# A change to a kernel

A Trainium2 kernel in Tile for eight cores. Each change is traced through the code before it is run; then its result is given, and at the end why.

## The inputs

From the reference program:

~~~python
D_MODEL = 1024
BATCH = 1
SEQ = 256
DEPTH = 2
HEAD_DIM = 64
HY_WIDTH = D_MODEL // 2
HY_ORDER = 2
HY_FILT_HIDDEN = 64
HY_POS_BANDS = 16
HY_EMB = 1 + 2 * HY_POS_BANDS
HY_FAST_DECAY_PCT = 0.3
HY_SLOW_DECAY_PCT = 1.5
HY_DECAY_TARGET = 1e-2
WINDOWS = (128, 512, 2048)
DILATIONS = (1, 4, 16)
N_GROUPS = 3
HEADS_PER_GROUP = 4
N_ATT_HEADS = N_GROUPS * HEADS_PER_GROUP
ATT_WIDTH = N_ATT_HEADS * HEAD_DIM
ATT_OUT = HEADS_PER_GROUP * HEAD_DIM
REL_BUCKETS = 32
REL_MAX_DISTANCE = 1024
D_FF = (8 * D_MODEL // 3) // 128 * 128
N_BRANCH = 2
IN_WIDTH = 3 * HY_WIDTH + 3 * ATT_WIDTH
EPS = 1e-6
NEG = -1e30
kernel_name = "hybrid_hyena_dilated_attn_macaron"
_first_inputs = setup_float32
_narrow_inputs = setup_float32
~~~

## The kernel

This version passes the check below.

~~~python
import math
import numpy as np
import concourse.bass as bass
from concourse import mybir
A3 = ("core_a", "core_b", "hbm")
BF = mybir.dt.bfloat16
F16 = mybir.dt.float16
F32 = mybir.dt.float32
AF = mybir.ActivationFunctionType
OP = mybir.AluOpType
AX = mybir.AxisListType
EPS = 1e-6
NEG = -1e30
LAG = 3
FILL = (4, 6, 3)
ASC = 2.0 ** -6
GSC = 2.0 ** -5
def input_shard_spec():
    return {
        "ffn1_w_gate": (None, None, A3), "ffn1_w_up": (None, None, A3), "ffn1_w_down": (None, A3, None),
        "ffn2_w_gate": (None, None, A3), "ffn2_w_up": (None, None, A3), "ffn2_w_down": (None, A3, None),
        "w_hy_proj": (None, None, A3), "w_at_proj": (None, None, A3), "w_out": (None, None, A3),
    }
def _perm():
    return np.concatenate([np.arange(0, 256, 2), np.arange(1, 256, 2)])
def _bucket(rel):
    rel = np.asarray(rel)
    n = np.abs(rel)
    nf = np.maximum(n, 1).astype(np.float32)
    large = 8 + (np.log(nf / np.float32(8)) / np.float32(math.log(128.0)) * np.float32(8)).astype(np.int32)
    large = np.minimum(large, 15)
    return np.where(rel > 0, 16, 0) + np.where(n < 8, n, large)
def _constants():
    tok = _perm()
    t = np.linspace(0.0, 1.0, 256, dtype=np.float32)
    w = np.float32(2.0 * math.pi / 256) * np.arange(256, dtype=np.float32)
    f = np.linspace(1e-4, 15, 16, dtype=np.float32)
    z = np.concatenate([t[:, None], np.cos(f[None] * w[:, None]), -np.sin(f[None] * w[:, None])], axis=1)
    zT = np.ascontiguousarray(z[tok].T.astype(np.float32))
    deltas = np.abs(np.linspace(math.log(1e-2) / 1.5, math.log(1e-2) / 0.3, 512, dtype=np.float32))
    dec = np.exp(-t[:, None].astype(np.float64) * deltas[None])
    dec2 = np.stack([dec, dec], 1)
    dec2[0, 1] = 0.0
    dec2 = dec2[tok].reshape(2, 128, 2, 512).transpose(1, 0, 2, 3)
    th = np.pi * (2 * np.arange(256)[None, :] + 1) * tok[:, None] / 512.0
    c, s = np.cos(th), -np.sin(th)
    fw = np.stack([c[:, :128], c[:, 128:], s[:, :128], s[:, 128:]], 1)
    fwd = fw.reshape(2, 128, 4, 128).transpose(1, 0, 2, 3)
    inv = fw.transpose(2, 1, 0)
    oh = np.zeros((33, 5, 256), np.float32)
    for ci, (g, sh) in enumerate([(0, -1), (0, 0), (0, 1), (1, 0), (2, 0)]):
        for u in range(255):
            d = 2 * (u - 127) + sh
            ok = abs(d) <= 64 if g == 0 else (d % (4 if g == 1 else 16) == 0)
            if ok:
                oh[int(_bucket(d)), ci, u] = 1.0
            else:
                oh[32, ci, u] = 1.0
        oh[32, ci, 255] = 1.0
    eye = np.eye(128, dtype=np.float32)
    up = np.zeros((128, 128), np.float32)
    dn = np.zeros((128, 128), np.float32)
    for i in range(127):
        up[i, i + 1] = 1.0
        dn[i + 1, i] = 1.0
    msk = np.zeros((64, 6, 8), np.float32)
    for i, j in enumerate((2, 4, 1, 3, 5)):
        for c in range(8):
            msk[j * 8 + c, i, c] = 1.0
    return dict(msk=msk.astype(np.float16), zT=zT, dec=np.ascontiguousarray(dec2.astype(np.float16)),
                fwd=np.ascontiguousarray(fwd.astype(np.float16)), inv=np.ascontiguousarray(inv.astype(np.float16)),
                oh=np.ascontiguousarray(oh.reshape(33, 1280)).astype(np.float16),
                eye=np.ascontiguousarray(np.stack([eye, up, dn], 1)).astype(np.float16))
def kernel(tc, ins, outs):
    nc = tc.nc
    out = outs[0]
    pid = nc.partition_id()
    par = pid % 2
    omp = (pid + 1) % 2
    hd = pid // 2
    cst = {k: nc.inline_tensor(v, name="cst_" + k) for k, v in _constants().items()}
    V, S, G, T, SY = nc.vector, nc.scalar, nc.gpsimd, nc.tensor, nc.sync
    with tc.sbuf_pool(name="pers", bufs=1) as P, tc.sbuf_pool(name="work", bufs=2) as W, \
            tc.psum_pool(name="ps", bufs=8) as PSP, tc.tile_pool(name="dr", bufs=1, space=bass.MemoryType.DRAM) as DR:
        su_cm = tc.sbuf_pool(name="setup", bufs=1)
        SU = su_cm.__enter__()
        def ps(shape, dt=F32):
            return PSP.tile(shape, dt, name="ps", tag="ps")
        loads = []
        deferring = [False]
        def load(out, in_, lag=LAG):
            if deferring[0]:
                queue.append(lambda: load_now(out, in_, lag))
            else:
                load_now(out, in_, lag)
        def load_now(out, in_, lag):
            ins_ = pin(SY.dma_start(out=out, in_=in_))
            if lag == 6:
                return
            if len(loads) >= lag:
                tc.add_manual_dep(ins_.ins, loads[-lag].name,
                                  mybir.DependencyInfo(mybir.DependencyClass.Sync, mybir.DependencyReason.DATA), reason="pace")
            loads.append(ins_.ins)
        queue = []
        def flush(n, after=None):
            first = True
            for _ in range(min(n, len(queue))):
                queue.pop(0)()
                if first and after is not None:
                    tc.add_manual_dep(loads[-1], after.ins.name,
                                      mybir.DependencyInfo(mybir.DependencyClass.Sync, mybir.DependencyReason.DATA), reason="pace")
                first = False
        def pin(i):
            return tc.keep_in_program_order(i)
        S.preload_act_table_set("silu_and_others")
        nhalf = P.tile([128, 1], F32, name="nhalf")
        pin(V.memset(nhalf[:], -0.5))
        ones = P.tile([128, 512], BF, name="ones")
        V.memset(ones[:], 1.0)
        pw = ps([128, 512])
        for n in range(8):
            T.matmul(pw[:], ones[:, 0:128], ones[:], start=True, stop=True)
        def RSQ(o, i):
            G.tensor_tensor(o, i, nhalf[:].to_broadcast(list(i.shape)), OP.pow)
        xt = SU.tile([128, 2, 1024], BF, name="xt")
        xo = SU.tile([128, 2, 128], BF, name="xo")
        xsrc = ins["x"][0].rearrange("(i b) f -> i b f", b=2)
        for b in range(2):
            SY.dma_start(out=xt[:, b], in_=xsrc[:, b])
        eyes = P.tile([128, 3, 128], F16, name="eyes")
        SY.dma_start(out=eyes[:], in_=cst["eye"][:])
        eye, sup, sdn = eyes[:, 0, :], eyes[:, 1, :], eyes[:, 2, :]
        FW = {}
        for l in range(2):
            for n in ("ffn1", "ffn2"):
                if (n, l) == ("ffn2", 1):
                    FW[n, l] = FW["ffn1", 0]
                    continue
                FW[n, l] = (P.tile([128, 8, 2, 336], BF, name=f"{n}gu{l}"), P.tile([128, 2, 1024], BF, name=f"{n}da{l}"),
                            P.tile([80, 1024], BF, name=f"{n}db{l}"))
        rowsa = SU.tile([16, 128], BF, name="rowsa")
        SY.dma_start(out=rowsa[:], in_=ins["ffn1_norm"].rearrange("l (k p) -> (l k) p", p=128))
        zT = SU.tile([33, 256], F32, name="zT")
        load(zT[:], cst["zT"][:])
        w1b = SU.tile([33, 2, 64], BF, name="w1b")
        load(w1b[:], ins["hy_filt_w1"].rearrange("l k h -> k l h"), 6)
        w2b = SU.tile([128, 64], BF, name="w2b")
        load(w2b[:], ins["hy_filt_w2"].rearrange("l k h -> (l k) h"), 6)
        load(FW["ffn1", 0][0][:, :, 0, :], ins["ffn1_w_gate"][0].rearrange("(k p) f -> p k f", p=128))
        fb = SU.tile([128, 2], BF, name="fb")
        load(fb[:, 0:1], ins["hy_filt_b1"].rearrange("l (h o) -> (l h) o", o=1), 6)
        load(fb[:, 1:2], ins["hy_filt_b2"].rearrange("l (h o) -> (l h) o", o=1), 6)
        oh = SU.tile([33, 1280], F16, name="oh")
        load(oh[:], cst["oh"][:], 6)
        tab = SU.tile([33, 3], BF, name="tab")
        V.memset(tab[32:33, :], NEG)
        load(tab[0:32, :], ins["rel_bias"].rearrange("r (g h) -> r g h", h=4)[:, :, bass.ds(hd, 1)], 6)
        w3b = SU.tile([128, 4, 64], BF, name="w3b")
        load(w3b[:], ins["hy_filt_w3"].rearrange("l k (q c) -> (l k) q c", q=4)[:, :, bass.ds(pid * 64, 64)], 6)
        dec = SU.tile([128, 4, 64], F16, name="dec")
        load(dec[:], cst["dec"].rearrange("p b d c -> p (b d) c")[:, :, bass.ds(pid * 64, 64)], 6)
        load(FW["ffn1", 0][0][:, :, 1, :], ins["ffn1_w_up"][0].rearrange("(k p) f -> p k f", p=128))
        rows = SU.tile([64, 128], BF, name="rows")
        V.memset(rows[:], 0.0)
        rowix = {}
        r = 0
        for n in ("ffn1_norm", "mix_norm", "ffn2_norm"):
            SY.dma_start(out=rows[r:r + 16, :], in_=ins[n].rearrange("l (k p) -> (l k) p", p=128))
            for l in range(2):
                rowix[n, l] = r + 8 * l
            r += 16
        def load_gu(n, l, split):
            gu = FW[n, l][0]
            for j, w in enumerate(("gate", "up")):
                src = ins[f"{n}_w_{w}"][l].rearrange("(k p) f -> p k f", p=128)
                st = 8 // split
                for q in range(split):
                    load(gu[:, q * st:(q + 1) * st, j, :], src[:, q * st:(q + 1) * st])
        def load_d(n, l, split):
            gu, da, db = FW[n, l]
            d = ins[f"{n}_w_down"][l]
            if split == 1:
                load(da[:], d[0:256, :].rearrange("(j p) f -> p j f", p=128))
            else:
                for j in range(2):
                    load(da[:, j], d[j * 128:(j + 1) * 128, :])
            load(db[:], d[256:336, :])
        wi = [P.tile([128, 8, 768], BF, name=f"wi{l}") for l in range(2)]
        wgt = [P.tile([128, 8, 256], BF, name=f"wgt{l}") for l in range(2)]
        why = [P.tile([64, 8, 128], BF, name=f"why{l}") for l in range(2)]
        wat = [P.tile([64, 4, 128], BF, name=f"wat{l}") for l in range(2)]
        wo = [P.tile([128, 8, 128], BF, name=f"wo{l}") for l in range(2)]
        def load_wi(l, idx):
            src = ins["w_in"][l].rearrange("(k p) f -> p k f", p=128)
            cols = []
            for t in (0, 1, 2):
                cols.append((t * 512, pid * 64))
            for (t, g) in ((1, 0), (2, 0), (0, 0), (0, 1), (0, 2), (1, 1), (1, 2), (2, 1), (2, 2)):
                cols.append((1536 + t * 768 + g * 256, hd * 64))
            for i in idx:
                base, dyn = cols[i]
                load(wi[l][:, :, i * 64:(i + 1) * 64], src[:, :, base:base + 512 if i < 3 else base + 256][:, :, bass.ds(dyn, 64)])
        def load_wg(l, ts=(0, 1)):
            gsrc = ins["w_gate"][l].rearrange("(k p) f -> p k f", p=128)
            for t in ts:
                for q in range(2):
                    load(wgt[l][:, q * 4:q * 4 + 4, t * 128:(t + 1) * 128],
                         gsrc[:, q * 4:q * 4 + 4, t * 1024:(t + 1) * 1024][:, :, bass.ds(pid * 128, 128)])
        def load_wp(l):
            load(wat[l][:], ins["w_at_proj"][l].rearrange("(c p) f -> p c f", p=64))
            load(why[l][:], ins["w_hy_proj"][l].rearrange("(c p) f -> p c f", p=64))
            src = ins["w_out"][l].rearrange("(k p) f -> p k f", p=128)
            for q in range(2):
                load(wo[l][:, q * 4:q * 4 + 4], src[:, q * 4:q * 4 + 4])
        rowix["bg", 0] = r
        SY.dma_start(out=rows[r:r + 4, :], in_=ins["b_gate"].rearrange("l (t f) -> (l t) f", t=2)[:, bass.ds(pid * 128, 128)])
        r += 4
        for n in ("q_norm", "k_norm"):
            rowix[n] = r
            SY.dma_start(out=rows[r:r + 2, 0:64], in_=ins[n][:, :])
            r += 2
        SY.dma_start(out=xo[:], in_=xsrc[:, :, bass.ds(pid * 128, 128)])
        msk = SU.tile([64, 6], F16, name="msk")
        SY.dma_start(out=msk[:], in_=cst["msk"][:, :, bass.ds(pid, 1)].rearrange("p j o -> p (j o)"))
        load_d("ffn1", 0, 1)
        crow = SU.tile([1, 22, 64], BF, name="crow")
        cbrow = P.tile([1, 6, 64], BF, name="cbrow")
        load(crow[:, 0:18, :], ins["hy_conv_w"].rearrange("l a (t c) -> (l a t) c", t=3).unsqueeze(0)[:, :, bass.ds(pid * 64, 64)], 6)
        load(crow[:, 18:22, :], ins["hy_skip"].rearrange("l o c -> (l o) c").unsqueeze(0)[:, :, bass.ds(pid * 64, 64)], 6)
        load(cbrow[:], ins["hy_conv_b"].rearrange("l (t c) -> (l t) c", t=3).unsqueeze(0)[:, :, bass.ds(pid * 64, 64)], 6)
        fwd = P.tile([128, 2, 4, 128], F16, name="fwd")
        load(fwd[:], cst["fwd"][:])
        load_wi(0, (3, 4, 0, 1, 2, 5, 6, 7, 8, 9, 10, 11))
        inv = P.tile([128, 4, 256], F16, name="inv")
        onesd = P.tile([128, 1], BF, name="onesd")
        V.memset(onesd[:], 1.0 / 1024)
        eyeb = P.tile([128, 128], BF, name="eyeb")
        V.tensor_copy(eyeb[:], eye)
        RS = 0.5 / ASC
        NS = 42
        xg = {i: P.tile([128, 2, 8, 128], F16, name=f"xg{i}") for i in range(1, 4)}
        xg[4], xg[5] = xg[1], xg[2]
        ssg = {i: P.tile([128, 2, 8], F32, name=f"ssg{i}") for i in range(1, 6)}
        a2 = {}
        for i in range(4):
            a2[i] = P.tile([128, 2, 8, 128], F16, name=f"a2{i}") if i < 2 else a2[i - 2]
        hyr = P.tile([64, 8, 256], F16, name="hyr")
        atr = P.tile([64, 8, 128], F16, name="atr")
        yg = P.tile([128, 2, 8, 128], F16, name="yg")
        og = xg[3][:].bitcast(BF)
        shared = [t[:] for t in [xg[1], xg[2], xg[3]] + list(ssg.values()) + [a2[0], a2[1], hyr, atr, yg]]
        cc_cm = tc.collective(replica_groups=[list(range(8))], shared_outs=shared, sems=NS)
        cc = cc_cm.__enter__()
        nsem = [0]
        def bcast(dst, src, acq, **kw):
            s = cc.sems[nsem[0]]
            nsem[0] += 1
            inc = cc.remote_dma_broadcast_einops(dst, src, remote_sem=s, **kw)
            cc.wait_inc(s, inc, acquire=[acq])
        gt = P.tile([128, 2, 4, 256], F16, name="gt")
        hT = SU.tile([128, 2, 8, 128], F16, name="hT")
        h0s = []
        for b in range(2):
            ss = SU.tile([128, 1], F32, name="ss0", bufs=2)
            S.activation(gt[:, b].bitcast(BF).rearrange("p r f -> p (r f)"), xt[:, b, :], AF.Square, accum_out=ss[:])
            V.tensor_scalar(ss[:], ss[:], 1.0 / 1024, EPS, OP.mult, OP.add)
            RSQ(ss[:], ss[:])
            h0 = SU.tile([128, 1024], F16, name="h0", bufs=2)
            V.tensor_scalar_mul(h0[:], xt[:, b, :], ss[:])
            h0s.append(h0)
        pca = ps([128, 16], BF)
        T.transpose(pca[:], rowsa[:], eyeb[0:16, 0:16])
        g0 = SU.tile([128, 16], F32, name="g0")
        V.tensor_copy(g0[:], pca[:])
        for b in range(2):
            pt = ps([128, 8, 128], F16)
            for k in range(8):
                T.transpose(pt[:, k, :], h0s[b][:, k * 128:(k + 1) * 128], eye)
            V.tensor_tensor(hT[:, b, 0:6], pt[:, 0:6], g0[:, 0:6].unsqueeze(2).to_broadcast([128, 6, 128]), OP.mult)
            for k in (6, 7):
                S.activation(hT[:, b, k], pt[:, k], AF.Copy, scale=g0[:, k:k + 1])
        pw = ps([128, 512])
        for n in range(4):
            pin(T.matmul(pw[:], ones[:, 0:128], ones[:], start=True, stop=True))
        bgh = P.tile([128, 4], F32, name="bgh")
        gqk = P.tile([128, 2, 2], F32, name="gqk")
        gcur = P.tile([128, 5, 3], F32, name="gcur")
        xres = P.tile([128, 256], F32, name="xres")
        xrg = P.tile([128, 256], F32, name="xrg")
        def setup_cols():
            i0 = rowix["bg", 0]
            V.tensor_scalar_mul(bgh[:], colv[:, i0:i0 + 4], 0.5)
            for t, n in enumerate(("q_norm", "k_norm")):
                V.tensor_scalar_mul(gqk[:, :, t], colv[:, rowix[n]:rowix[n] + 2], 0.125 if t == 0 else 1.0)
            pown = ps([128, 6])
            sel = SU.tile([64, 128], BF, name="sel")
            V.tensor_copy(sel[:], rows[:])
            T.matmul(pown[:], sel[:], msk[:], start=True, stop=True)
            for q, sc in enumerate((GSC, GSC * RS, GSC * 0.5)):
                V.tensor_scalar_mul(gcur[:, :, q], pown[:, 0:5], sc)
            for b in range(2):
                pt = ps([128, 128], BF)
                T.transpose(pt[:], xo[:, b, :], eyeb[:])
                V.tensor_copy(xres[:, b * 128:(b + 1) * 128], pt[:])
            V.tensor_scalar_mul(xrg[:], xres[:], gcur[:, 0, 0:1])
        def send_x(i, b, pr, scale, q, wm=0):
            bs = slice(b * 128, (b + 1) * 128)
            x16 = W.tile([128, 128], F16, name="x16")
            ev = V.scalar_tensor_tensor(x16[:], pr[:], gcur[:, i - 1, q:q + 1], xrg[:, bs], OP.mult, OP.add)
            bcast(xg[i][:, b], x16[:], xg[i][:, b], repeat="R p f -> S p R f")
            flush({(2, 1): 8, (3, 0): 2, (3, 1): 4, (4, 0): 2, (4, 1): 99}.get((i, b), 0), ev)
            V.scalar_tensor_tensor(xres[:, bs], pr[:], scale, xres[:, bs], OP.mult, OP.add)
            sq = W.tile([128, 128], BF, name="sq")
            S.activation(sq[:], xres[:, bs], AF.Square)
            pm = ps([128, 1])
            T.matmul(pm[:], sq[:], onesd[:], start=True, stop=True)
            if wm:
                warm(sq[:], wm)
            sc = W.tile([128, 1], F32, name="sc")
            V.tensor_copy(sc[:], pm[:])
            bcast(ssg[i][:, b], sc[:], ssg[i][:, b], repeat="R p f -> S p (R f)")
            if i < 5:
                S.activation(xrg[:, bs], xres[:, bs], AF.Copy, scale=gcur[:, i, 0:1])
        def reduce_x(fi, b, i, wm=0):
            pr = ps([128, 128])
            for R in range(8):
                T.matmul(pr[:], eye, a2[fi][:, b, R, :], start=(R == 0), stop=(R == 7))
            send_x(i, b, pr, RS, 1, wm)
        def bcast_row(col, dst, mul):
            dgn = W.tile([128, 128], F16, name="dgn")
            V.tensor_scalar(dgn[:], eye, col, mul, OP.mult, OP.mult)
            pb = ps([128, 128])
            T.matmul(pb[:], ones[:, 0:128], dgn[:], start=True, stop=True)
            V.tensor_copy(dst, pb[:])
        def norm_col(i, b):
            ms = W.tile([128, 1], F32, name="ms")
            V.reduce_sum(ms[:], ssg[i][:, b], AX.X)
            V.tensor_scalar(ms[:], ms[:], EPS, None, OP.add)
            RSQ(ms[:], ms[:])
            return ms
        BL = ((0, 128), (128, 128), (256, 80))
        class FF:
            def __init__(self, n, l, b, fi, rhs, norm=None):
                self.w = FW[n, l]
                self.b, self.fi, self.rhs, self.norm = b, fi, rhs, norm
                self.pg = {}
                self.rb = None
                self.act = W.tile([128, 3, 128], F16, name="act")
            def gu(self, j, qs=(0, 1)):
                o, m = BL[j]
                if j not in self.pg:
                    self.pg[j] = ps([128, 2, 128])
                pg = self.pg[j]
                for q in qs:
                    for k in range(8):
                        T.matmul(pg[0:m, q, :], self.w[0][:, k, q, o:o + m], self.rhs[:, k, :], start=(k == 0), stop=(k == 7))
            def col(self):
                self.ms = norm_col(*self.norm)
            def bc(self):
                self.rb = W.tile([128, 128], F32, name="rb")
                bcast_row(self.ms[:], self.rb[:], 1.0 / GSC)
            def acts(self, j):
                o, m = BL[j]
                pg, rb, act = self.pg[j], self.rb, self.act
                s = W.tile([128, 128], F16, name="s")
                if rb is None:
                    S.activation(s[0:m], pg[0:m, 0, :], AF.Silu)
                    V.scalar_tensor_tensor(act[0:m, j, :], pg[0:m, 1, :], ASC, s[0:m], OP.mult, OP.mult)
                else:
                    gr = W.tile([128, 128], F16, name="gr")
                    ur = W.tile([128, 128], F16, name="ur")
                    V.tensor_tensor(gr[0:m], pg[0:m, 0, :], rb[0:m], OP.mult)
                    S.activation(s[0:m], gr[0:m], AF.Silu)
                    V.scalar_tensor_tensor(ur[0:m], pg[0:m, 1, :], ASC, rb[0:m], OP.mult, OP.mult)
                    V.tensor_tensor(act[0:m, j, :], s[0:m], ur[0:m], OP.mult)
            def down(self, act_only=False):
                _, da, db = self.w
                act = self.act
                part = W.tile([128, 8, 128], F16, name="part")
                for hf in range(2):
                    pd = ps([128, 4, 128])
                    for o in range(4):
                        c = (hf * 4 + o) * 128
                        for j in range(2):
                            T.matmul(pd[:, o, :], da[:, j, c:c + 128], act[:, j, :], start=(j == 0), stop=False)
                        T.matmul(pd[:, o, :], db[:, c:c + 128], act[0:80, 2, :], start=False, stop=True)
                    if hf == 0 or act_only:
                        S.activation(part[:, hf * 4:hf * 4 + 4, :], pd[:], AF.Copy)
                    else:
                        ev = V.tensor_copy(part[:, 4:8, :], pd[:])
                bcast(a2[self.fi][:, self.b], part[:], a2[self.fi][:, self.b], rearrange="R p S f -> S p R f")
                if self.fi in (1, 2):
                    flush(3 if self.fi == 2 else 2, ev)
        def table(name):
            tc.keep_in_program_order(S.preload_act_table_set(name))
        def warm(stat, n):
            pw = ps([128, 512])
            for _ in range(n):
                T.matmul(pw[0:stat.shape[1], :], stat, ones[0:stat.shape[0], :], start=True, stop=True)
        cvw = [P.tile([128, 3, 192], F16, name=f"cw{l}") for l in range(2)]
        bt = P.tile([128, 512], BF, name="bt")
        def filters():
            w1f = SU.tile([33, 2, 64], F32, name="w1f")
            V.tensor_copy(w1f[:], w1b[:])
            w2f = SU.tile([128, 64], F32, name="w2f")
            V.tensor_copy(w2f[:], w2b[:])
            fbf = SU.tile([128, 2], F32, name="fbf")
            V.tensor_copy(fbf[:], fb[:])
            MAG = 12582912.0
            def sin_of(pm, bias, dst):
                a = SU.tile([128, 256], F32, name="sa")
                nn = SU.tile([128, 256], F32, name="sn")
                V.tensor_scalar(a[:], pm[:], bias, None, OP.add)
                V.tensor_scalar(nn[:], a[:], 1.0 / (2 * math.pi), MAG, OP.mult, OP.add)
                V.tensor_scalar(nn[:], nn[:], MAG, -2 * math.pi, OP.subtract, OP.mult)
                V.tensor_tensor(a[:], a[:], nn[:], OP.add)
                V.tensor_scalar(a[:], a[:], 3.14159, -3.14159, OP.min, OP.max)
                S.activation(dst, a[:], AF.Sin)
            pm = ps([128, 256])
            for l in range(2):
                T.matmul(pm[l * 64:(l + 1) * 64, :], w1f[:, l, :], zT[:], start=True, stop=True)
            h1 = SU.tile([128, 256], F32, name="h1")
            sin_of(pm, fbf[:, 0:1], h1[:])
            yield
            pm2 = ps([128, 256])
            for l in range(2):
                q = slice(l * 64, (l + 1) * 64)
                T.matmul(pm2[q, :], w2f[q, :], h1[q, :], start=True, stop=True)
            h2 = SU.tile([128, 256], F16, name="h2")
            sin_of(pm2, fbf[:, 1:2], h2[:])
            yield
            kd = SU.tile([128, 2, 2, 2, 2, 64], F16, name="kd")
            for l in range(2):
                q = slice(l * 64, (l + 1) * 64)
                for tb in range(2):
                    pk = ps([128, 4, 64])
                    T.matmul(pk[:].rearrange("p a c -> p (a c)"), h2[q, tb * 128:(tb + 1) * 128], w3b[q].rearrange("p a c -> p (a c)"), start=True, stop=True)
                    for o in range(2):
                        V.tensor_tensor(kd[:, tb, :, l, o, :], pk[:, o * 2:o * 2 + 2, :], dec[:, tb * 2:tb * 2 + 2], OP.mult)
            sqk = SU.tile([128, 2, 2, 2, 2, 64], BF, name="sqk")
            S.activation(sqk[:], kd[:], AF.Square)
            yield
            pss = ps([128, 2])
            for hf in range(2):
                n = 0
                for tb in range(2):
                    for d in range(2):
                        (pin if n == 0 else (lambda x: x))(T.matmul(pss[:, hf:hf + 1], sqk[:, tb, d, hf].rearrange("p o c -> p (o c)"), ones[:, 0:1], start=(n == 0), stop=(n == 3)))
                        n += 1
            rsc = SU.tile([128, 2], F32, name="rsc")
            V.tensor_scalar(rsc[:], pss[:], EPS, None, OP.add)
            RSQ(rsc[:], rsc[:])
            yield
            pmn = SU.tile([128, 2, 2, 256], F16, name="pmn")
            kf = kd[:].rearrange("p t d l o c -> p t d (l o c)")
            V.tensor_tensor(pmn[:, 0], kf[:, :, 0, :], kf[:, :, 1, :], OP.add)
            V.tensor_tensor(pmn[:, 1], kf[:, :, 0, :], kf[:, :, 1, :], OP.subtract)
            rs = SU.tile([128, 256], F32, name="rs")
            for hf in range(2):
                bcast_row(rsc[:, hf:hf + 1], rs[:, hf * 128:(hf + 1) * 128], 1.0 / 256)
            skb = SU.tile([128, 256], F32, name="skb")
            for n0, n1 in ((0, 512), (512, 1024), (1024, 1408)):
                pb = ps([128, 512])
                T.matmul(pb[:, 0:n1 - n0], ones[0:1, 0:128], crow[:].rearrange("p a c -> p (a c)")[:, n0:n1], start=True, stop=True)
                for l in range(2):
                    a, e = max(n0, l * 576), min(n1, l * 576 + 576)
                    if a < e:
                        S.activation(cvw[l][:].rearrange("p a c -> p (a c)")[:, a - l * 576:e - l * 576], pb[:, a - n0:e - n0], AF.Copy)
                if n1 == 1408:
                    V.tensor_scalar_mul(skb[:], pb[:, 1152 - n0:1408 - n0], 1.0 / 256)
            yield
            for fbk in range(4):
                pf = ps([128, 256])
                ri = fbk // 2
                for tb in range(2):
                    T.matmul(pf[:], fwd[:, tb, fbk, :], pmn[:, ri, tb, :], start=(tb == 0), stop=(tb == 1))
                if ri == 0:
                    V.tensor_tensor(gt[:, 0, fbk, :], pf[:], rs[:], OP.mult)
                    V.tensor_tensor(gt[:, 0, fbk, :], gt[:, 0, fbk, :], skb[:], OP.add)
                    S.activation(gt[:, 0, fbk + 2, :], gt[:, 0, fbk, :], AF.Copy)
                else:
                    V.tensor_tensor(gt[:, 1, fbk - 2, :], pf[:], rs[:], OP.mult)
                    S.activation(gt[:, 1, fbk, :], gt[:, 1, fbk - 2, :], AF.Copy, scale=-1.0)
            yield
        def bias_table():
            trep = SU.tile([128, 1280], BF, name="trep")
            for n, (n0, n1, g) in enumerate(((0, 512, 0), (512, 768, 0), (768, 1024, 1), (1024, 1280, 2))):
                pb = ps([128, 512])
                T.matmul(pb[:, 0:n1 - n0], tab[:, g:g + 1].to_broadcast([33, 128]), oh[:, n0:n1], start=True, stop=True)
                if n % 2:
                    V.tensor_copy(trep[:, n0:n1], pb[:, 0:n1 - n0])
                else:
                    S.activation(trep[:, n0:n1], pb[:, 0:n1 - n0], AF.Copy)
            scr = DR.tile([128 * 1280], BF, name="scr")
            pin(SY.dma_start(out=scr[:].rearrange("(p f) -> p f", p=128), in_=trep[:]))
            return scr
        def bias_load(scr):
            fl = scr[0:128 * 1279].rearrange("(i w) -> i w", w=1279)
            pin(SY.dma_start(out=bt[:, 0:256].rearrange("p (a w) -> p a w", a=2),
                        in_=fl[:, bass.ds(omp * 256 + 127, 512)].rearrange("p (a w) -> p a w", a=2)[:, :, 0:128]))
            for c in (3, 4):
                d = pin(SY.dma_start(out=bt[:, (c - 1) * 128:c * 128], in_=fl[:, c * 256 + 127:c * 256 + 255]))
            return d
        def fill(n):
            if n:
                pw = ps([128, 512])
                for _ in range(n):
                    pin(T.matmul(pw[:], ones[:, 0:128], ones[:], start=True, stop=True))
        def mixer(l, i, MX, early, kv_first):
            X = xg[i]
            wiw, wgw = wi[l], wgt[l]
            pkv = ps([128, 2, 128])
            phy = ps([128, 2, 192])
            def kvhy(b):
                for k in range(8):
                    T.matmul(phy[:, b, :], X[:, b, k, :], wiw[:, k, 0:192], start=(k == 0), stop=(k == 7))
                for k in range(8):
                    T.matmul(pkv[:, b, :], X[:, b, k, :], wiw[:, k, 192:320], start=(k == 0), stop=(k == 7))
            if kv_first:
                kvhy(0)
                early()
            else:
                early()
                kvhy(0)
            xp = MX.tile([128, 8, 128], F16, name="xp", bufs=1)
            V.tensor_copy(xp[:], X[:, bass.ds(par, 1)].rearrange("p o k t -> p (o k) t"))
            kvhy(1)
            mst = MX.tile([128, 2], F32, name="mst", bufs=1)
            V.reduce_sum(mst[:], ssg[i][:], AX.X)
            V.tensor_scalar(mst[:], mst[:], EPS, GSC * GSC, OP.add, OP.mult)
            rt = MX.tile([128, 2], F32, name="rt", bufs=1)
            S.activation(rt[:], mst[:], AF.Ln)
            S.activation(rt[:], rt[:], AF.Exp, scale=-0.5)
            mo = MX.tile([128, 2], F32, name="mo", bufs=1)
            V.tensor_copy(mo[:, 0:1], mst[:, bass.ds(par, 1)])
            eo = MX.tile([128, 3], F32, name="eo", bufs=1)
            V.tensor_scalar_mul(eo[:, 0:1], mo[:, 0:1], EPS)
            V.tensor_scalar_mul(eo[:, 1:3], mst[:], EPS)
            qsq = MX.tile([128, 7, 64], F32, name="qsq", bufs=1)
            ssq = MX.tile([128, 7], F32, name="ssq", bufs=1)
            rq = MX.tile([128, 7], F32, name="rq", bufs=1)
            qk = MX.tile([128, 7, 64], F16, name="qk", bufs=1)
            pow_ = ps([128, 448])
            for k in range(8):
                T.matmul(pow_[:], xp[:, k, :], wiw[:, k, 320:768], start=(k == 0), stop=(k == 7))
            hp = MX.tile([128, 2, 192], F16, name="hp", bufs=1)
            for b in range(2):
                pin(S.activation(hp[:, b, :], phy[:, b, :], AF.Copy, scale=rt[:, b:b + 1]))
            hw = MX.tile([128, 3, 2, 192], F16, name="hw", bufs=1)
            for tap in range(3):
                pin(V.tensor_tensor(hw[:, tap], hp[:], cvw[l][:, tap:tap + 1, :].to_broadcast([128, 2, 192]), OP.mult))
            pin(S.activation(qsq[:, 5:7, :], pkv[:, :, 0:64], AF.Square))
            pin(V.reduce_sum(ssq[:, 5:7], qsq[:, 5:7], AX.X))
            V.scalar_tensor_tensor(rq[:, 5:7], ssq[:, 5:7], 1.0 / 64, eo[:, 1:3], OP.mult, OP.add)
            pin(V.tensor_copy(mo[:, 1:2], rt[:, bass.ds(par, 1)]))
            dgs = []
            for b in range(2):
                dgn = W.tile([128, 128], F16, name="dgn")
                pin(V.tensor_scalar_mul(dgn[:], eye, rt[:, b:b + 1]))
                dgs.append(dgn)
            pin(S.activation(qsq[:, 0:5, :], pow_[:, 0:320].rearrange("p (h d) -> p h d", d=64), AF.Square))
            pin(V.reduce_sum(ssq[:, 0:5], qsq[:, 0:5], AX.X))
            pin(V.tensor_scalar(rq[:, 0:5], ssq[:, 0:5], 1.0 / 64, eo[:, 0:1], OP.mult, OP.add))
            pin(S.activation(rq[:], rq[:], AF.Ln))
            pin(S.activation(rq[:], rq[:], AF.Exp, scale=-0.5))
            pin(V.tensor_tensor(qk[:, 5:7, :], pkv[:, :, 0:64], rq[:, 5:7].unsqueeze(2).to_broadcast([128, 2, 64]), OP.mult))
            pin(V.tensor_tensor(qk[:, 0:5, :], pow_[:, 0:320].rearrange("p (h d) -> p h d", d=64), rq[:, 0:5].unsqueeze(2).to_broadcast([128, 5, 64]), OP.mult))
            pc = ps([128, 2, 192])
            for b in range(2):
                mats = [(eye, hw[:, 1, b]), (eye, hw[:, 2, 1] if b == 0 else hw[:, 0, 0]), (sup, hw[:, 0, 1]) if b == 0 else (sdn, hw[:, 2, 0])]
                pin(T.matmul(pc[:, b, :], ones[0:1, 0:128], cbrow[:, l * 3:l * 3 + 3].rearrange("p a c -> p (a c)"), start=True, stop=False))
                for n, (m, rr) in enumerate(mats):
                    T.matmul(pc[:, b, :], m, rr, start=False, stop=(n == 2))
            pbr = ps([128, 256])
            for b in range(2):
                pin(T.matmul(pbr[:, b * 128:(b + 1) * 128], ones[:, 0:128], dgs[b][:], start=True, stop=True))
            psc = ps([128, 512])
            pin(T.matmul(psc[:], eyeb[:], bt[:], start=True, stop=False, skip_group_check=True))
            pgt = {}
            def gates(t):
                pg = ps([128, 2, 128])
                for b in range(2):
                    for k in range(8):
                        pin(T.matmul(pg[:, b, :], wgw[:, k, t * 128:(t + 1) * 128], X[:, b, k, :], start=(k == 0), stop=(k == 7)))
                pgt[t] = pg
            if l == 1:
                gates(1)
            hc = MX.tile([128, 2, 192], F16, name="hc", bufs=1)
            pin(S.activation(hc[:], pc[:], AF.Copy))
            pt = ps([64, 7, 128], F16)
            for j in (5, 6, 0, 1, 2, 3, 4):
                pin(T.transpose(pt[:, j, :], qk[:, j, :], eye))
            qt = MX.tile([64, 7, 128], F16, name="qt", bufs=1)
            pin(V.tensor_scalar_mul(qt[:, 0:3, :], pt[:, 0:3, :], gqk[0:64, l, 0:1]))
            pin(V.tensor_scalar_mul(qt[:, 3:4, :], pt[:, 3:4, :], gqk[0:64, l, 1:2]))
            pin(S.activation(qt[:, 4:7, :], pt[:, 4:7, :], AF.Copy, scale=gqk[0:64, l, 1:2]))
            def dft(z):
                pu = ps([128, 4, 64])
                for fbk in range(4):
                    for b in range(2):
                        pin(T.matmul(pu[:, fbk, :], fwd[:, b, fbk, :], z[:, b, :], start=(b == 0), stop=(b == 1)))
                return pu
            def mulf(pu, o):
                tt = MX.tile([128, 2, 4, 64], F16, name="tt", bufs=2)
                c0 = (l * 2 + o) * 64
                for n in range(2):
                    pin(V.tensor_tensor(tt[:, n], pu[:], gt[:, n, :, c0:c0 + 64], OP.mult))
                return tt
            def idft(tt):
                pv = ps([128, 2, 64])
                for b in range(2):
                    bs = slice(b * 128, (b + 1) * 128)
                    n = 0
                    for tn in range(2):
                        for fbk in range(4):
                            fi = fbk if tn == 0 else (fbk + 2) % 4
                            pin(T.matmul(pv[:, b, :], inv[:, fi, bs], tt[:, tn, fbk, :], start=(n == 0), stop=(n == 7)))
                            n += 1
                return pv
            def gate(pv, o):
                zn = MX.tile([128, 2, 64], F16, name="zn", bufs=2)
                pin(V.tensor_tensor(zn[:], pv[:], hc[:, :, 64 * (o + 1):64 * (o + 2)], OP.mult))
                return zn[:]
            z = hc[:, :, 0:64]
            pu = dft(z)
            pin(T.matmul(psc[:, 256:384], qt[:, 1, :], qt[:, 3, :], start=False, stop=False, skip_group_check=True))
            pin(T.matmul(psc[:, 384:512], qt[:, 2, :], qt[:, 4, :], start=False, stop=False, skip_group_check=True))
            pin(T.matmul(psc[:, 0:256], qt[:, 0, :], qt[:, 5:7, :].rearrange("p a t -> p (a t)"), start=False, stop=True, skip_group_check=True))
            tt = mulf(pu, 0)
            if l == 1:
                gates(0)
            nm = MX.tile([128, 1], F32, name="nm", bufs=1)
            pin(V.tensor_reduce(nm[:], psc[:], AX.X, OP.max, negate=True))
            pv = idft(tt)
            pr = MX.tile([128, 512], F16, name="pr", bufs=1)
            den = MX.tile([128, 1], F32, name="den", bufs=1)
            pin(S.activation(pr[:], psc[:], AF.Exp, bias=nm[:], accum_out=den[:]))
            vv = MX.tile([128, 4, 64], F16, name="vv", bufs=1)
            pin(S.activation(vv[:, 2:4, :], pow_[:, 320:448].rearrange("p (h d) -> p h d", d=64), AF.Copy, scale=mo[:, 1:2]))
            for b in range(2):
                pin(S.activation(vv[:, b, :], pkv[:, b, 64:128], AF.Copy, scale=rt[:, b:b + 1]))
            z = gate(pv, 0)
            pin(V.reciprocal(den[:], den[:]))
            dg = MX.tile([128, 128], F16, name="dg", bufs=1)
            pin(V.tensor_scalar_mul(dg[:], eye, den[:]))
            pu = dft(z)
            ppt = ps([128, 4, 128])
            for j in range(4):
                pin(T.matmul(ppt[:, j, :], pr[:, j * 128:(j + 1) * 128], dg[:], start=True, stop=True))
            tt = mulf(pu, 1)
            prt = MX.tile([128, 4, 128], F16, name="prt", bufs=1)
            pin(S.activation(prt[:], ppt[:], AF.Copy))
            pv = idft(tt)
            pya = ps([64, 128])
            for j in range(4):
                pin(T.matmul(pya[:], vv[:, j, :], prt[:, j, :], start=(j == 0), stop=(j == 3)))
            ya = MX.tile([64, 128], F16, name="ya", bufs=1)
            pin(S.activation(ya[:], pya[:], AF.Copy))
            bcast(atr[:], ya[:], atr[:], repeat="R p f -> S p R f")
            table("silu_and_others")
            z = gate(pv, 1)
            pz = ps([64, 2, 128], F16)
            for b in range(2):
                pin(T.transpose(pz[:, b, :], z[:, b, :], eye))
            zt = MX.tile([64, 256], F16, name="zt", bufs=1)
            ev = pin(V.tensor_copy(zt[:], pz[:].rearrange("p b t -> p (b t)")))
            bcast(hyr[:], zt[:], hyr[:], repeat="R p f -> S p R f")
            flush(2, ev)
            if l == 0:
                gates(1)
                gates(0)
            rbm = MX.tile([128, 256], F32, name="rbm", bufs=1)
            pin(V.tensor_copy(rbm[:], pbr[:]))
            tg = MX.tile([128, 2, 256], F32, name="tg", bufs=1)
            for t in (1, 0):
                V.tensor_tensor(tg[:, t, :], pgt[t][:].rearrange("p b t -> p (b t)"), rbm[:], OP.mult)
                S.activation(tg[:, t, :], tg[:, t, :], AF.Tanh, bias=bgh[:, l * 2 + t:l * 2 + t + 1], scale=0.5)
            fill(FILL[0] if l == 1 else 0)
            pat = ps([128, 256])
            for h in range(4):
                pin(T.matmul(pat[:], wat[l][:, h, :], atr[:, 2 * h:2 * h + 2, :].rearrange("p a t -> p (a t)"), start=(h == 0), stop=(h == 3)))
            yb = MX.tile([128, 256], F32, name="yb", bufs=1)
            V.scalar_tensor_tensor(yb[:], tg[:, 1, :], 1.0, pat[:], OP.add, OP.mult)
            y16 = MX.tile([128, 256], F16, name="y16", bufs=1)
            for b in range(2):
                bs = slice(b * 128, (b + 1) * 128)
                phyo = ps([128, 128])
                for c in range(8):
                    pin(T.matmul(phyo[:], why[l][:, c, :], hyr[:, c, bs], start=(c == 0), stop=(c == 7)))
                ya2 = MX.tile([128, 128], F32, name="ya2", bufs=2)
                V.scalar_tensor_tensor(ya2[:], tg[:, 0, bs], 1.0, phyo[:], OP.add, OP.mult)
                ev = V.tensor_tensor(y16[:, bs], ya2[:], yb[:, bs], OP.add)
                bcast(yg[:, b], y16[:, bs], yg[:, b], repeat="R p f -> S p R f")
                if b:
                    flush(2, ev)
            fill(FILL[1])
            for b in range(2):
                px = ps([128, 128])
                for k in range(8):
                    pin(T.matmul(px[:], wo[l][:, k, :], yg[:, b, k, :], start=(k == 0), stop=(k == 7)))
                fill(FILL[2])
                send_x(i + 1, b, px, 0.5, 2)
        flt = filters()
        F = [FF("ffn1", 0, b, 0, hT[:, b]) for b in range(2)]
        next(flt)
        for j in range(3):
            F[0].gu(j, (0,))
        next(flt)
        for j in range(3):
            F[1].gu(j, (0,))
        for j in range(3):
            F[0].gu(j, (1,))
            F[0].acts(j)
        for j in range(3):
            F[1].gu(j, (1,))
            F[1].acts(j)
        F[0].down(True)
        pcol = ps([128, 64], BF)
        T.transpose(pcol[:], rows[:], eyeb[0:64, 0:64])
        colv = P.tile([128, 64], F32, name="colv")
        V.tensor_copy(colv[:], pcol[:])
        setup_cols()
        F[1].down()
        table("natural_log_exp_and_others")
        scr = bias_table()
        load(inv[:], cst["inv"][:])
        load_wg(0, (0,))
        bias_load(scr)
        load_wg(0, (1,))
        load_wp(0)
        next(flt)
        reduce_x(0, 0, 1, 0)
        next(flt)
        mx_cm = tc.sbuf_pool(name="mixp", bufs=1)
        MX = mx_cm.__enter__()
        def early0():
            reduce_x(0, 1, 1, 3)
            next(flt)
            next(flt)
            load_gu("ffn2", 0, 2)
            load_d("ffn2", 0, 2)
            load_gu("ffn1", 1, 2)
            deferring[0] = True
            load_d("ffn1", 1, 2)
            load_wi(1, (3, 4, 0, 1, 2, 5, 6, 7, 8, 9, 10, 11))
            load_wg(1)
            load_wp(1)
        mixer(0, 1, MX, early0, False)
        F = [FF("ffn2", 0, b, 1, xg[2][:, b], (2, b)) for b in range(2)]
        H = [FF("ffn1", 1, b, 2, xg[3][:, b], (3, b)) for b in range(2)]
        def first(f):
            f.gu(0)
            f.col()
            f.gu(1)
            f.bc()
            f.acts(0)
            f.acts(1)
            f.gu(2)
            f.acts(2)
        first(F[0])
        F[1].gu(0)
        F[1].col()
        F[0].down()
        F[1].gu(1)
        F[1].bc()
        F[1].acts(0)
        F[1].acts(1)
        F[1].gu(2)
        F[1].acts(2)
        reduce_x(1, 0, 3)
        F[1].down()
        H[0].gu(0)
        H[0].col()
        H[0].gu(1)
        reduce_x(1, 1, 3)
        H[0].bc()
        H[0].acts(0)
        H[0].acts(1)
        H[0].gu(2)
        H[0].acts(2)
        H[1].gu(0)
        H[1].col()
        H[0].down()
        H[1].gu(1)
        H[1].bc()
        H[1].acts(0)
        H[1].acts(1)
        H[1].gu(2)
        H[1].acts(2)
        reduce_x(2, 0, 4)
        H[1].down()
        table("natural_log_exp_and_others")
        load_gu("ffn2", 1, 2)
        load_d("ffn2", 1, 2)
        mixer(1, 4, MX, lambda: reduce_x(2, 1, 4), True)
        F = [FF("ffn2", 1, b, 3, xg[5][:, b], (5, b)) for b in range(2)]
        first(F[0])
        F[1].gu(0)
        F[1].col()
        F[0].down()
        F[1].gu(1)
        F[1].bc()
        F[1].acts(0)
        F[1].acts(1)
        F[1].gu(2)
        F[1].acts(2)
        eyr = P.tile([128, 128], F16, name="eyr")
        V.tensor_scalar_mul(eyr[:], eye, 1.0 / RS)
        osrc = out[0].rearrange("(i b) f -> i b f", b=2)
        def final(b):
            xl = W.tile([128, 128], F16, name="xl")
            V.tensor_copy(xl[:], xres[:, b * 128:(b + 1) * 128])
            po = ps([128, 128])
            T.matmul(po[:], xl[:], eyr[:], start=True, stop=False)
            for R in range(8):
                T.matmul(po[:], a2[3][:, b, R, :], eye, start=False, stop=(R == 7))
            ob = W.tile([128, 128], BF, name="ob")
            S.activation(ob[:], po[:], AF.Copy, scale=RS)
            bcast(og[:, b], ob[:], og[:, b], repeat="R p f -> S p R f")
        F[1].down()
        for b in range(2):
            final(b)
        cc_cm.__exit__(None, None, None)
        for b in range(2):
            SY.dma_start(out=osrc[:, b, :], in_=og[:, b].rearrange("p r f -> p (r f)"))
        mx_cm.__exit__(None, None, None)
        su_cm.__exit__(None, None, None)
~~~

## The check

Each version is built for the chip and then run in the instruction-level simulator with its race detector on. The run must end, and the outputs must be finite and agree with the reference within bounds. A version can fail by a data race, a semaphore race, a deadlock, NaN or inf, wrong values, a read of memory that it has not written, or a refusal by the build. The simulator fills memory that was never written with NaN and refuses most reads of bytes that still belong to an earlier tile. Tile gives a tile its slot at its first write; tiles of one tag take their slots in the order in which the code first writes them, while other ready work may be reordered; a deadlock over slots is found when the kernel is built.

## Change 1, to the kernel above

~~~diff
--- before.py
+++ after.py
@@ -436,10 +436,14 @@
                     pk = ps([128, 4, 64])
                     T.matmul(pk[:].rearrange("p a c -> p (a c)"), h2[q, tb * 128:(tb + 1) * 128], w3b[q].rearrange("p a c -> p (a c)"), start=True, stop=True)
                     for o in range(2):
-                        V.tensor_tensor(kd[:, tb, :, l, o, :], pk[:, o * 2:o * 2 + 2, :], dec[:, tb * 2:tb * 2 + 2], OP.mult)
+                        pin(V.tensor_tensor(kd[:, tb, :, l, o, :], pk[:, o * 2:o * 2 + 2, :], dec[:, tb * 2:tb * 2 + 2], OP.mult))
             sqk = SU.tile([128, 2, 2, 2, 2, 64], BF, name="sqk")
             S.activation(sqk[:], kd[:], AF.Square)
             yield
+            pmn = SU.tile([128, 2, 2, 256], F16, name="pmn")
+            kf = kd[:].rearrange("p t d l o c -> p t d (l o c)")
+            pin(V.tensor_tensor(pmn[:, 0], kf[:, :, 0, :], kf[:, :, 1, :], OP.add))
+            V.tensor_tensor(pmn[:, 1], kf[:, :, 0, :], kf[:, :, 1, :], OP.subtract)
             pss = ps([128, 2])
             for hf in range(2):
                 n = 0
@@ -448,13 +452,10 @@
                         (pin if n == 0 else (lambda x: x))(T.matmul(pss[:, hf:hf + 1], sqk[:, tb, d, hf].rearrange("p o c -> p (o c)"), ones[:, 0:1], start=(n == 0), stop=(n == 3)))
                         n += 1
             rsc = SU.tile([128, 2], F32, name="rsc")
-            V.tensor_scalar(rsc[:], pss[:], EPS, None, OP.add)
-            RSQ(rsc[:], rsc[:])
+            pin(V.tensor_scalar(rsc[:], pss[:], EPS, None, OP.add))
+            S.activation(rsc[:], rsc[:], AF.Ln)
+            S.activation(rsc[:], rsc[:], AF.Exp, scale=-0.5)
             yield
-            pmn = SU.tile([128, 2, 2, 256], F16, name="pmn")
-            kf = kd[:].rearrange("p t d l o c -> p t d (l o c)")
-            V.tensor_tensor(pmn[:, 0], kf[:, :, 0, :], kf[:, :, 1, :], OP.add)
-            V.tensor_tensor(pmn[:, 1], kf[:, :, 0, :], kf[:, :, 1, :], OP.subtract)
             rs = SU.tile([128, 256], F32, name="rs")
             for hf in range(2):
                 bcast_row(rsc[:, hf:hf + 1], rs[:, hf * 128:(hf + 1) * 128], 1.0 / 256)
@@ -486,7 +487,7 @@
             trep = SU.tile([128, 1280], BF, name="trep")
             for n, (n0, n1, g) in enumerate(((0, 512, 0), (512, 768, 0), (768, 1024, 1), (1024, 1280, 2))):
                 pb = ps([128, 512])
-                T.matmul(pb[:, 0:n1 - n0], tab[:, g:g + 1].to_broadcast([33, 128]), oh[:, n0:n1], start=True, stop=True)
+                pin(T.matmul(pb[:, 0:n1 - n0], tab[:, g:g + 1].to_broadcast([33, 128]), oh[:, n0:n1], start=True, stop=True))
                 if n % 2:
                     V.tensor_copy(trep[:, n0:n1], pb[:, 0:n1 - n0])
                 else:
@@ -728,19 +729,18 @@
         bias_load(scr)
         load_wg(0, (1,))
         load_wp(0)
-        next(flt)
-        reduce_x(0, 0, 1, 0)
+        reduce_x(0, 0, 1, 2)
         next(flt)
         mx_cm = tc.sbuf_pool(name="mixp", bufs=1)
         MX = mx_cm.__enter__()
         def early0():
-            reduce_x(0, 1, 1, 3)
+            reduce_x(0, 1, 1, 4)
             next(flt)
             next(flt)
             load_gu("ffn2", 0, 2)
             load_d("ffn2", 0, 2)
+            deferring[0] = True
             load_gu("ffn1", 1, 2)
-            deferring[0] = True
             load_d("ffn1", 1, 2)
             load_wi(1, (3, 4, 0, 1, 2, 5, 6, 7, 8, 9, 10, 11))
             load_wg(1)
~~~

### Trace

1. Hunks in diff order.
- `kd` products: four `V.tensor_tensor` become pinned.
- `pmn`/`kf` block: moved from after the fourth `yield` to before `pss`. It writes SU tile `pmn` [128,2,2,256] and reads `kd`; the first write is pinned.
- `rsc`: the add is pinned, and GpSimd `RSQ` becomes ScalarE `Ln` then `Exp` with scale -0.5, in place on [128,2] F32.
- `bias_table`: the matmul into `pb` (tag `ps`) is pinned.
- Main sequence: one `next(flt)` before `reduce_x(0, 0, ...)` is removed; warm counts go 0→2 and 3→4.
- `early0`: `deferring[0] = True` moves ahead of `load_gu("ffn1", 1, 2)`, so four more loads enter `queue`.

2. `kd` pinning. Question: can a fixed VectorE order block a producer? Each product reads `pk`, from a matmul on `h2` and `w3b`, plus `dec`. `h2` comes from segment 2, traced before `F[1].gu`. Nothing traced later feeds it, so the pin only fixes an order already satisfiable.

3. `pmn`. It needs all of `kd[:, :, 0]` and `kd[:, :, 1]`. The loops l=0..1, tb=0..1, o=0..1 each write `kd[:, tb, :, l, o, :]`, covering both d. All eight writes precede the new place in the text. Shapes: `kf[:, :, 0, :]` is [128,2,256], matching `pmn[:, 0]`. Fully written and in SBUF.

4. `rsc`. `Ln` then `Exp(-0.5 ln v)` gives v^-0.5, the value `RSQ` gave with `nhalf`. The input is a sum of squares plus 1e-6, so positive. The set `natural_log_exp_and_others` is preloaded by `table(...)` before this segment runs, and the Trainium skill's ScalarE page says that set holds both functions. Operands are SBUF F32, legal on ScalarE.

5. `bias_table` pin. `tab` and `oh` were loaded at setup; `pb` is evacuated by V for odd n and S for even n. The matmul waits only on earlier work, so no cycle shows.

6. Generator count. Yields in `filters()` after the change:
- 1 after `h1`
- 2 after `h2`
- 3 after `sqk`
- 4 after `rsc` (the context line `yield` remains)
- 5 after the `cvw`/`skb` block
- 6 after the `for fbk in range(4)` block that writes `gt`

Calls of `next(flt)` after the change:
- one after `F = [FF("ffn1", 0, ...)]`
- one after `F[0].gu(j, (0,))`
- one after `reduce_x(0, 0, 1, 2)`
- two inside `early0`

That is five; the old code had six. `early0` is called once, by `mixer(0, 1, MX, early0, False)`; layer 1 passes `lambda: reduce_x(2, 1, 4)`. No other `next(flt)` is printed.

7. Which work is lost? Call 3 runs `kd` and `sqk`; call 4 runs `pmn`, `pss` and `rsc`; call 5 runs `rs`, `cvw` and `skb`. The generator then rests at yield 5. `cvw` is written before its use in `hw`, so the convolution is sound. The sixth segment, the only writer of the filter spectrum (`V.tensor_tensor(gt[:, 0, fbk, :], pf[:], rs[:], OP.mult)` and its siblings), is never traced.

8. Is `gt` then never written? Setup has `S.activation(gt[:, b].bitcast(BF)..., xt[:, b, :], AF.Square, ...)` for b=0,1: 1024 two-byte elements per b, which is all of `gt[:, b]` = 4*256 fp16. So every byte holds bf16 patterns of x². The reads in `mulf` hit written bytes of the same tile, so this is not an unwritten read.

9. What does `mulf` read? A bf16 pattern seen as fp16 has exponent field = bf16 exponent >> 3. For x² near 1 (0x3F80) the value is 1.875; for x² from 2 to below 256 it lies from 2 to 4; for 2^-7 to 2 it lies in 1 to 2. So `gt` is finite and close to 2, where the real spectrum carries the factor 1/256 from `bcast_row(..., 1.0 / 256)` and `skb`. The values are certainly wrong in both layers and both orders.

10. Does it stay finite? `fwd` and `inv` are the same cosine and sine tables, so forward then inverse gives 256 on the diagonal. With factor about 1.9, `pv` is near 480 times z, more with the swapped `tn = 1` half. Order 0: `zn` in F16 is some 500 times a product of two `hc` entries. Order 1: `dft` of 256 such tokens grows by about 11, giving `tt` (F16) near 10^4 for `hc` of order one, with tails toward 65504. Then `pv` is again about 480 times larger: near 2.3e5 times a product of two `hc` entries, before the swapped half.
`gate(pv, 1)` writes that, times a third `hc` entry, into F16 `zn`, whose limit is 65504.

11. Scale of `hc`. `hp` is scaled by `rt`, the reciprocal RMS, so it is normalised; `w_in` and `hy_conv_w` magnitudes are not printed. For `hc` near 1 overflow is plain; at 0.5 the typical product is near 3e4 and tails of three-way products over 16384 entries per core exceed 65504. Only an `hc` well below 0.2 would keep it finite. An inf in `zn` then passes through the identity transpose into `pz`.

12. Deferred loads. Queue order: 4 `ffn1` gu, 3 down, 12 `wi[1]`, 4 `wgt[1]`, 4 projections = 27. Mixer 0 flushes 2 (`hyr`) and 2 (`yg`, b=1), then `send_x(2, 1)` flushes 8: 12 done, so `ffn1` layer 1 is traced before `H[0].gu(0)`. Then 2+2+2+4+3+2+3 = 18 pass before `mixer(1, ...)`: 30 ≥ 27. The later 7 `ffn2` loads go at (4,1) with 99. All written before being read.

13. Warm counts: `warm(sq[:], 2)` opens one more `ps` tile with two matmuls into [128,512], one bank, with start set each time and no reader. `reduce_x(0, 0, ...)` needs nothing from the filters, so the shift of segments blocks nothing.

14. Weighing. The missing sixth `next(flt)` is certain on every schedule and leaves x² bits as the hyena spectrum. Races, slots and loads close. The forecast is failure, with fp16 overflow in the second gate bringing inf and NaN; finite wrong values are the alternative if `hc` is small or the conversion saturates, on which the Trainium skill does not say.

Verdict before the run: it produces NaN or inf (chance of passing: 2 in 100).

### Result

The version produced NaN or inf.

~~~text
concourse.bass_interp.WorkerFailure: Worker process crashed during simulation: 5 (exit code 1), 6 (exit code 1), 7 (exit code 1)
Worker 5 raised bass_rust.NonfiniteError: tt_839 has 1683 nonfinite elements, 20.54443359375%
(The other workers' errors are in this exception's `raised`, and on stderr.)
~~~

## Trying a fix

Steps 6 to 9 found it: five `next(flt)` calls for six segments. Worker 5's `tt_839` count, 1683, is 20.54% of 8192, one [128, 64] slice that `idft` reads; overflow there, likely second order, precedes step 10's gate. The removed call must return, after `reduce_x(0, 0, 1, 2)`.

~~~diff
--- before.py
+++ after.py
@@ -732,4 +732,5 @@
         reduce_x(0, 0, 1, 2)
         next(flt)
+        next(flt)
         mx_cm = tc.sbuf_pool(name="mixp", bufs=1)
         MX = mx_cm.__enter__()
~~~

Six calls now reach the sixth yield, so `gt` gets its spectrum before `mulf` of layer 0. Segments 3 and 4 run after the first reduction, before the mixer's pool opens; each `ps` tile they take is read out in program order. `Ln` and `Exp` follow the table preload. The remaining risk is a fault hidden so far in the moved pins, the early `pmn` or the extra deferred loads, though the queue count closes. Chance of passing: 90 in 100.

The patched version passed the check.

The pass confirms that the patch cures the fault, though the patched version was not run on a chip. It gives up one effect of the change: the segment with `pmn` and `rsc` is traced before the mixer, as `rsc` was in the first kernel, instead of inside `early0`. The removed place would also make six calls, but would undo the `kd` shift; it was not run with the other hunks. "Likely second order" stays unproven, and no hunk was tested alone.

## Why change 1 failed

The rule that decides the case is Python's: a generator's code after the last `yield` it reached never runs, so six segments need six `next(flt)` calls; the counts come from the code. Before the change, the call ahead of `reduce_x(0, 0, ...)` supplied the sixth. A chip would be harmed too: the instructions that write the filter are absent, so its convolution would use x² bits (not run on a chip).

The trace in hindsight. The decisive steps were 6 and 7, which counted six yields against five calls, with 8 finding the leftover x² in `gt`. Step 14 is false on the place: "fp16 overflow in the second gate" names `zn`, but the nonfinite tile reported is `tt`, an earlier stage of the chain. Step 10 had put `tt` only "near 10^4" with "tails toward 65504", while about a fifth of one operand was nonfinite. Steps 10 and 11 rested on a guessed size of `hc`, as the weights are not printed. The first result settles that the values do not stay finite. Step 12 was recounted and is right: 27 queued loads, 12 flushed, then 18. Step 1 miscounted the pinned `kd` products as four: the loops over l, tb and o make eight, as step 3 says, and the forecast does not rest on it. The patched version passed with every other hunk in place, which bears out the steps that cleared the pins, `pmn`, `rsc` and the loads for this combination.

To carry over. When an edit moves work across `yield`s or removes a `next()`, count yields and calls again and check that the last segment, here the one that fills `gt`, is still reached before its reader; an earlier scratch use of the same tile keeps the read from showing as unwritten.
